# A change to a kernel

A Trainium2 kernel in Tile. Each change is traced through the code before it is run; then its result is given, and at the end why.

## The inputs

From the reference program:

~~~python
D_MODEL = 1024
BATCH = 1
SEQ = 128
DEPTH = 2
DEC_BATCH = 1
DEC_SEQ = 1024
PAST_LEN = 256
GRID_W = 64
N_EVEN = (DEPTH + 1) // 2
N_ODD = DEPTH // 2
HALF = D_MODEL // 2
S5_P = 16
S5_G = HALF // S5_P
S5_N = 64
S5_DT_MIN = 0.001
S5_DT_MAX = 0.1
DA_DK = 64
DA_DV = 2 * DA_DK
DA_HEADS = HALF // DA_DV
ROPE_THETA = 10000.0
ROPE_F = DA_DK // 4
Q_BLOCK = 128
SC_WIDTH = 3
LRU_WIDTH = HALF
LRU_BLOCKS = 8
LRU_BS = LRU_WIDTH // LRU_BLOCKS
LRU_CONV = 4
LRU_C = 8.0
D_FF = 2816
FFN_CONV = 3
AB_IN = 4 * HALF
CD_IN = 3 * HALF + 2 * LRU_WIDTH
EPS = 1e-6
kernel_name = "hybrid_s5_diffattn_shortconv_rglru_dit_step"
~~~

The reference program's inputs, by name, type and shape:

~~~text
x_prompt: float32 [1, 128, 1024]
x_sample: float32 [1, 1024, 1024]
cache_attn_k: float32 [1, 1, 256, 4, 2, 64]
cache_attn_v: float32 [1, 1, 256, 4, 128]
state_s5: float32 [1, 1, 2, 2, 32, 64]
state_rglru: float32 [1, 1, 2, 512]
c: float32 [1, 1024]
c_ctx: float32 [1024]
w_mod: float32 [2, 1024, 6144]
b_mod: float32 [2, 6144]
norm_g: float32 [2, 4, 1024]
w_in_ab: float32 [1, 1024, 2048]
w_out_ab: float32 [1, 1024, 1024]
s5_lam_re: float32 [1, 2, 32, 64]
s5_lam_im: float32 [1, 2, 32, 64]
s5_log_dt: float32 [1, 2, 32]
s5_b: float32 [1, 2, 2, 32, 64, 16]
s5_c: float32 [1, 2, 2, 32, 16, 64]
s5_d: float32 [1, 512]
s5_w_glu: float32 [1, 512, 512]
s5_b_glu: float32 [1, 512]
da_lam: float32 [1, 4, 64]
da_g: float32 [1, 128]
w_in_cd: float32 [1, 1024, 2560]
w_out_cd: float32 [1, 1024, 1024]
sc_conv_w: float32 [1, 3, 512]
lru_conv_w: float32 [1, 4, 512]
lru_conv_b: float32 [1, 512]
lru_w_a: float32 [1, 2, 8, 64, 64]
lru_b_a: float32 [1, 2, 512]
lru_w_x: float32 [1, 2, 8, 64, 64]
lru_b_x: float32 [1, 2, 512]
lru_lam: float32 [1, 2, 512]
ffn_w_up: float32 [2, 1024, 5632]
ffn_conv_w: float32 [2, 3, 5632]
ffn_conv_b: float32 [2, 5632]
ffn_w_down: float32 [2, 2816, 1024]
~~~

## The kernel

This version passes the check below. Parts that the changes do not touch are left out, as marked.

~~~python
import itertools
import math
from contextlib import ExitStack
import numpy as np
import concourse.bass as bass
import concourse.tile as tile
from concourse import mybir
F32 = mybir.dt.float32
F32R = mybir.dt.float32r
AF = mybir.ActivationFunctionType
OP = mybir.AluOpType
AX = mybir.AxisListType
PSUM = bass.MemoryType.PSUM
DRAM = bass.MemoryType.DRAM
T = 1152
TS = 1024
NT = 9
D = 1024
NFB = 22
# ... lines 20 to 27 stand in the diff
    pos = np.stack([(t // 64).astype(np.float32), (t % 64).astype(np.float32)])
    d = np.arange(128) % 64
    ang = pos[d // 32] * inv[d % 16][:, None]
    ang = ang.astype(np.float32)
    sign = np.where((d % 32) // 16 == 0, -1.0, 1.0).astype(np.float32)[:, None]
    rope = np.stack([np.cos(ang), np.sin(ang) * sign]).astype(np.float32)
# ... lines 34 to 44 left out
class K:
    def __init__(self, tc, a, o, ctx):
        self.tc, self.nc, self.a, self.o = tc, tc.nc, a, o
        self.P = lambda name, bufs, **kw: tc.tile_pool(name=name, bufs=bufs, **({} if kw.get("space") == DRAM else {"reuse_waits": "tile"}), **kw)
        self.dram = {}
        self.lastw, self.wdma = None, []
        P = lambda name, bufs, **kw: ctx.enter_context(self.P(name, bufs, **kw))
        self.dr = P("dr", 1, space=DRAM)
        self.cst = P("cst", 1)
        self._n = 0
    def nm(self, s="t"):
        self._n += 1
        return f"{s}_{self._n}"
    def scratch(self, name, shape):
        if name not in self.dram:
            self.dram[name] = self.dr.tile(list(shape), F32, name=name)
        return self.dram[name]
    def const(self, shape, name, dt=F32):
        return self.cst.tile(list(shape), dt, name=name)
    def sm(self, shape, name="sm"):
        n = int(np.prod(shape[1:]))
        return self.small.tile(list(shape), F32, tag=f"{name}{n}", name=name)
    def mm3(self, ps, xs, ys, first=True, last=True):
# ... lines 68 to 76 left out
    def split(self, raw, shape, eng=None):
        nc = self.nc
        hi = self.whi.tile(shape, F32R, tag="whi", name=self.nm("whi"))
        nc.scalar.activation(hi, raw, AF.Copy)
        lo = self.w.tile(shape, F32R, tag="w", name=self.nm("wlo"))
        (eng or nc.vector).tensor_tensor(lo, raw, f(hi), op=OP.subtract)
        return hi, lo
    def split_w(self, src, shape, eng=None):
        raw = self.wr.tile(shape, F32, tag="wr", name=self.nm("wr"))
# ... lines 86 to 90 left out
        return self.split(raw, shape, eng)
    def wcol(self, w, c0):
        return self.split_w(w[:, c0:c0 + 128].rearrange("(k p) c -> p k c", p=128), [128, 8, 128])
    def setup(self):
        nc, a = self.nc, self.a
        self.misc = self.const([128, 290], "misc")
        nc.sync.dma_start(self.misc, a["c_misc"])
        self.id = self.misc[:, 0:128]
        self.eye16 = self.misc[0:16, 128:144]
        self.sgn = self.misc[:, 144:145]
        self.rmask = self.misc[:, 146:290]
        self.mhalf = self.const([128, 1], "mhalf")
        nc.vector.memset(self.mhalf, -0.5)
        self.ones = self.const([128, 1], "ones")
# ... lines 105 to 116 stand in the diff
        v = self.sm([128, m], name + "v")
        nc.gpsimd.tensor_scalar(v[:p], ss, 1.0 / n, EPS, op0=OP.mult, op1=OP.add)
        r = self.sm([128, m], name)
        mh = self.mhalf[:p] if m == 1 else self.mhalf[:p].to_broadcast([p, m])
        nc.gpsimd.tensor_tensor(r[:p], v[:p], mh, op=OP.pow)
        return r[:p]
    def silu_cols(self, psp, tmp):
        nc, a = self.nc, self.a
        raw = tmp.tile([16, 128], F32, name="craw")
        nc.sync.dma_start(raw[0:8], a["c"].rearrange("o (k p) -> (o k) p", p=128))
        nc.sync.dma_start(raw[8:16], a["c_ctx"].rearrange("(k p) -> k p", p=128))
        act = tmp.tile([16, 128], F32, name="cact")
        nc.scalar.activation(act, raw, AF.Silu)
        ps = psp.tile([128, 16], F32, tag="pt", name="silps")
# ... lines 131 to 134 left out
    def finish_row(self, ps, l, j, h0, w, rowp, tag, col=None):
        nc, a = self.nc, self.a
        bufs = {"bufs": 2} if tag == "V" else {}
# ... lines 138 to 140 left out
        nc.vector.tensor_tensor(r, ps, bm, op=OP.add)
# ... lines 142 to 152 left out
            t = psp.tile([128, n, 2], F32, tag="ps", name=self.nm("mct"))
# ... lines 154 to 156 left out
    def rows(self, l, j):
        return self.scratch(f"rows{l}{j}", [2, D])
    def mod_pe(self, l, js, psp, rowp, tag, cols=None):
        nc, a = self.nc, self.a
        for j in js:
            for h in range(2):
                ps = psp.tile([2, 512], F32, tag="ps", name=self.nm("mps"))
                for q in range(4):
                    wt = self.wr.tile([128, 2, 512], F32, tag="wr", name=self.nm("wm"))
# ... lines 166 to 185 left out
    def mod_dve(self, l, j, h0, w, pool, psp, pstag, rowp, tag):
        nc, a = self.nc, self.a
        acc = [pool.tile([128, w], F32, tag="macc", bufs=2, name=self.nm("macc")) for _ in range(2)]
        for k in range(8):
            wt = pool.tile([128, w], F32, tag="mw", bufs=3, name=self.nm("mw"))
# ... lines 191 to 197 left out
        ps = psp.tile([128, w], F32, tag=pstag, name=self.nm("mps"))
        for v in range(2):
            hi = pool.tile([128, w], F32R, tag="mw", bufs=3, name=self.nm("mhi"))
            nc.scalar.activation(hi, acc[v], AF.Copy)
            lo = pool.tile([128, w], F32R, tag="mw", bufs=3, name=self.nm("mlo"))
# ... lines 203 to 206 left out
    def table(self, pool, tag, l, j, v, c0=0, w=D):
        nc = self.nc
        t = pool.tile([128, w], F32, tag=tag, name=self.nm(f"tab{l}{j}{v}_"))
        nc.scalar.dma_start(t, self.rows(l, j)[v:v + 1, c0:c0 + w].to_broadcast([128, w]))
        return t
    def sumsq(self, y, junk, n=""):
        nc = self.nc
        w = D // len(y)
        ss = self.sm([128, len(y)], "ss" + n)
        for i, p in enumerate(y):
            nc.scalar.activation(junk[:, i * w:i * w + w], p, AF.Square, accum_out=ss[:, i:i + 1])
        if len(y) == 2:
            s1 = self.sm([128, 1], "s1" + n)
            nc.vector.tensor_tensor(s1, ss[:, 0:1], ss[:, 1:2], op=OP.add)
            return s1
        return ss
    def post(self, x, y, tmp, ga):
        nc = self.nc
        w = D // len(y)
        rs = self.rstd(self.sumsq(y, tmp if self.junk is None else self.junk), D)
        for i, p in enumerate(y):
# ... lines 228 to 251 stand in the diff
        wh, wl = W
        for i0, i1 in ch:
            ps = psp.tile([128, 512], F32, tag=tag, name=self.nm("pps"))
            o = ps[:, :i1 - i0]
            self.mm3(o, [(wh[:, k, :], wl[:, k, :]) for k in range(8)],
                     [(hh[:, k, i0:i1], hl[:, k, i0:i1]) for k in range(8)])
            use(o, i0, i1)
    def tp(self, shape):
        n = int(np.prod(shape[1:]))
        if self.tpt is None or self.tpo + n > self.STn:
            self.tpt = self.ST.tile([128, self.STn], F32, tag=self.STt, name=self.nm("tp"))
            self.tpo = 0
        v = self.tpt[:shape[0], self.tpo:self.tpo + n]
# ... lines 265 to 268 left out
    def tt(self, a, b, op, out=None, eng=None):
        if out is None:
            out = self.tp(a.shape)
        (eng or self.nc.vector).tensor_tensor(out, a, b, op=op)
        return out
    def mul(self, a, b, out=None):
        return self.tt(a, b, OP.mult, out)
    def add(self, a, b, out=None):
# ... lines 277 to 279 left out
    def ts(self, a, s0, s1=None, op0=OP.mult, op1=OP.add, out=None):
# ... lines 281 to 287 left out
    def expm1(self, x, one=0.0):
# ... lines 289 to 294 left out
        c1 = 0.693359375
# ... lines 296 to 314 left out
        t1 = self.mul(ai, bi)
        t2 = self.mul(ar, bi)
        t3 = self.mul(ai, br)
# ... lines 318 to 326 left out
        C = lambda shape, name: self.s5c.tile(list(shape), F32, name=name)
        def cols(dst, src, rows=32):
# ... lines 329 to 351 left out
        c1 = float(np.float32(6.28125))
# ... lines 353 to 359 left out
        sh = self.tp([128, 32])
        nc.scalar.activation(sh, ang, AF.Sin, scale=0.5)
        cm = self.ts(self.mul(sh, sh), -2.0)
        cs = self.ts(cm, 1.0, None, OP.add)
# ... lines 364 to 387 left out
        for _ in range(3):
# ... lines 389 to 402 left out
        self.ts(ui, self.sgn, None, out=self.Li[:, 0])
# ... lines 404 to 422 left out
        lo = slice(64, 128)
        self.ini, self.rin = C([128, 2, 32], "ini"), C([128, 2, 32], "rin")
        nc.vector.tensor_copy(self.ini, self.h0)
        t0, t1, t2, t3 = (self.tp([128, 32]) for _ in range(4))
# ... lines 427 to 434 left out
        ps = psp.tile([16, 32], F32, tag="p5", bufs=2, name="dps")
# ... lines 436 to 438 left out
    def s5_prep(self, b, psp):
        nc, a = self.nc, self.a
        G_ = 4
        g0 = G_ * b
        L = lambda shape, n: self.SL.tile(list(shape), F32, tag="L", name=self.nm(n))
        Q = lambda tag, shape: self.SP.tile(list(shape), F32, tag=tag, bufs={"et": 2, "b": 5, "d": 4}[tag], name=self.nm(tag))
        V, G = nc.vector, nc.gpsimd
        pb = lambda x, w: x[:, :, g0:g0 + G_].rearrange("q i g -> q g i")[:, :, :, None].to_broadcast([128, G_, w, 16])
        E = [L([128, G_, 144], "E") for _ in range(2)]
# ... lines 448 to 483 left out
        cc, bb = (x[:, :, g0 % 8:g0 % 8 + 4] for x in self.ccbb)
        ca = [self.SC.tile([128, G_, 10, 16], F32, tag=f"ca{r}", bufs=2, name=self.nm("ca")) for r in range(2)]
        bc = lambda x, n: x[:, :, None, :].to_broadcast([128, G_, n, 16])
        for r, x0, x1, op in ((0, 0, 1, OP.add), (1, 1, 0, OP.subtract)):
# ... lines 488 to 512 left out
        M = L([128, G_, 128], "M")
        for j in range(8):
            nc.scalar.dma_start(M[j * 16:j * 16 + 16], kt[:, :, (7 - j) * 16:(7 - j) * 16 + 128])
        W = self.SC.tile([128, G_, 2, 128], F32, tag="W", bufs=2, name=self.nm("W"))
        for r, x1, op in ((0, 1, OP.subtract), (1, 0, OP.add)):
# ... lines 518 to 526 left out
    def s5_main(self, b, tabs, psp):
        nc = self.nc
        ca, M, W, E = tabs
        G_ = 4
        g0 = G_ * b
        fb, f0 = divmod(g0, 8)
        S = lambda shape, n: self.ST.tile(list(shape), F32, tag="S", name=self.nm(n))
        V, G = nc.vector, nc.gpsimd
        lo, up = slice(64, 128), slice(0, 64)
        u = self.U[fb][:, f0:f0 + G_]
        R = S([128, G_, 144], "R")
# ... lines 538 to 551 left out
        G.tensor_tensor(x[0], x[0], x[1], op=OP.add)
        V.tensor_tensor(x[2], x[2], x[3], op=OP.subtract)
# ... lines 554 to 594 left out
        V = nc.vector
        fin = self.ST.tile([128, 2, 32], F32, tag="S", name="fin")
        t = self.ST.tile([128, 4, 32], F32, tag="S", name="fint4")
        for sl, m, add0, add1 in ((slice(0, 64), 4, OP.subtract, OP.add), (slice(64, 128), 0, OP.add, OP.subtract)):
# ... lines 599 to 603 left out
        ps = psp.tile([64, 128], F32, tag="p5", bufs=2, name="finps")
# ... lines 605 to 617 left out
        Y, G = {}, {}
        blocks = [(q, k) for q in range(4) for k in range(4)]
        def load(i):
            if i < 16:
                q, k = blocks[i]
                y = tile("y", NY)
                nc.sync.dma_start(y.rearrange("p (j c) -> p j c", j=8), ys[k, :, :, q * 36:q * 36 + 36])
                Y[i] = y.rearrange("p (j c) -> p c j", j=8)
        def split(i):
            if i < 16:
                h, l = G[i] = tile("g", NG, F32R), tile("g", NG, F32R)
                pin(nc.scalar.activation(v(h), Y[i], AF.Copy))
                pin((nc.vector if i >= NG // 2 else nc.gpsimd).tensor_tensor(v(l), Y[i], f(v(h)), op=OP.subtract))
# ... lines 631 to 640 left out
        raws, W = [], []
# ... lines 642 to 699 left out
        sh, sc = cols
# ... lines 701 to 719 left out
            hh = big.tile([128, 8, T], F32R, tag="big", name="hh")
            hl = big.tile([128, 8, T], F32R, tag="big", name="hl")
# ... lines 722 to 744 left out
                u = QT.tile([128, 8, 144], F32, tag="U", bufs=2, name=self.nm("u"))
# ... lines 746 to 776 left out
    def ctx_kv(self, psp):
        nc, a = self.nc, self.a
        QT = self.QT
# ... lines 780 to 783 left out
            ps = psp.tile([128, 2, 128], F32, tag="ps", name=self.nm("ckps"))
            for b in range(2):
                nc.tensor.transpose(ps[:, b], ck[:, b, h * 128:h * 128 + 128], self.id)
            o = QT.tile([128, 2, 256], F32, tag="V", bufs=2, name=self.nm("cko"))
# ... lines 788 to 791 left out
        cv = QT.tile([128, 2, 512], F32, tag="Q", name="cv")
# ... lines 793 to 795 left out
        nc.vector.tensor_tensor(cv, cv, ch, op=OP.subtract)
        for x, y in ((0, ch), (1, cv)):
            nc.sync.dma_start(vh[x, 0:256].rearrange("(b t) e -> t b e", t=128), y)
    def qkv_v(self, hh, hl, psp):
        nc, a = self.nc, self.a
        QT = self.QT
# ... lines 802 to 809 left out
                ps = psp.tile([128, 512], F32, tag="ps", name=self.nm("vps"))
# ... lines 811 to 813 left out
                v = QT.tile([128, 2, 256], F32, tag="V", bufs=2, name=self.nm("v"))
# ... lines 815 to 819 left out
                    v = QT.tile([128, 2, 256], F32, tag="V", bufs=2, name=self.nm("v"))
                    nc.scalar.activation(v[:, 0], ps[:, :256], AF.Copy)
                    nc.sync.dma_start(self.o["o_v"][0, 0].rearrange("t h e -> t (h e)")[:, cs], v[:, 0])
    def qkv_qk(self, hh, hl, psp, fill):
        nc, a = self.nc, self.a
        QT = self.QT
# ... lines 826 to 840 left out
                    tp = psp.tile([128, 128], F32, tag="ps", name=self.nm("nkps"))
                    nc.tensor.transpose(tp, r[:, TS:T], self.id)
                    nk = QT.tile([128, 2, 256], F32, tag="V", bufs=2, name=self.nm("nk"))
# ... lines 844 to 876 left out
    def attn(self):
# ... lines 878 to 880 left out
        with ExitStack() as ctx:
            P = lambda name, bufs, **kw: ctx.enter_context(self.P(name, bufs, **kw))
# ... lines 883 to 934 left out
                A = u.A[m] = psA.tile([128, 1536], F32, tag="A", name=self.nm("sA"))
# ... lines 936 to 970 left out
            def H(u, b, act):
                if b in groups(u):
                    k = min(4, u.n // 128 - b)
                    vh, vl = (x[:, b:b + k, u.i * 128:u.i * 128 + 128] for x in u.w)
                    if act:
                        pin(nc.scalar.activation(vh, u.wf[b][:, :k], AF.Copy))
                    else:
                        pin(nc.vector.tensor_copy(vh, u.wf[b][:, :k]))
                    late = u in us[-2:]
                    pin((nc.vector if late else nc.gpsimd).tensor_tensor(vl, u.wf[b][:, :k], f(vh), op=OP.subtract))
            def sums(u, sp):
                for j, b in enumerate(u.qb):
                    pin(nc.tensor.matmul(sp[:, j:j + 1], o2[u.h][:, b * 128:b * 128 + 128], self.ones, start=True, stop=True))
# ... lines 984 to 1015 left out
                of = osb.tile([128, 258], F32, tag="of", name=self.nm("of"))
# ... lines 1017 to 1064 left out
            S(us[0], 1)
            S(us[1], 0)
            for k in range(N + 3):
                do(M, k, 1)
                do(M, k + 1, 0)
                do(E, k, 1)
# ... lines 1071 to 1077 stand in the diff
                if k == N - 1:
                    hctx[2].close()
                    hctx[0].close()
                    wo = self.mctx.enter_context(self.P("wo", 7, side="right"))
                    raws = self.out_raw(a["w_out_ab"][0], (4, 5, 6, 7, 0, 1, 2, 3), [(wo, "wo", D)])
                    raws = itertools.chain([next(raws) for _ in range(7)], raws)
                    g = lambda n=1: [next(glu, None) for _ in range(n)]
                    self.psG = self.mctx.enter_context(self.P("psG", 4, space=PSUM, side="right"))
                do(W_, k - 1, 0)
                do(T_, k - 1, 4)
                do(C, k, 0)
                do(H, k - 2, 8, False)
                do(C, k, 1)
                do(H, k - 2, 0, False)
# ... lines 1092 to 1118 left out
    def rows_cols(self, srcs, psp, tag, out):
        nc = self.nc
        done = 0
        rows = []
# ... lines 1123 to 1126 left out
            r = self.mid.tile([128, 128], F32, tag="mid", name=self.nm("rows"))
# ... lines 1128 to 1138 left out
    def out_raw(self, w_out, ks, places, prev=None):
        for n, k in enumerate(ks):
            p, t, w = places[n % len(places)]
            raw = [p.tile([128, w], F32, tag=t, name=self.nm("wo")) for _ in range(D // w)]
# ... lines 1143 to 1146 left out
            yield k, raw, w
    def out_split(self, raws, W, sigs=None):
        nc = self.nc
        C = self.C1.tile([128, 8, D], F32R, tag="C1", name=self.nm("Wo"))
        for n, (k, raw, w) in enumerate(raws):
            if k < 4:
                hi, lo = (p.tile([128, D], F32R, tag=t, name=self.nm("wo")) for p, t in ((self.whi, "whi"), (self.w, "w")))
            else:
                hi, lo = C[:, k * 2 - 8], C[:, k * 2 - 7]
            for i, r in enumerate(raw):
                h, l = (x[:, i * w:i * w + w] for x in (hi, lo))
                ins = nc.scalar.activation(h, r, AF.Copy)
                if sigs:
                    self.behind(ins, sigs(n))
# ... lines 1161 to 1167 stand in the diff
        ysc = self.scratch(f"y{l}", [8, 128, T])
        for t in range(NT):
            ts = slice(t * 128, t * 128 + 128)
            if l == 0:
                rb = self.rsb.tile([128, 4, 128], F32, tag="rb", name=self.nm("rb"))
                nc.sync.dma_start(rb, self.scratch("rs", [4, NT, 128])[None, :, t].to_broadcast([128, 4, 128]))
            yr = self.mid.tile([128, 8, 128], F32, tag="mid", name=self.nm("yr"))
            kept = keep if t == 0 else {}
            runs = [slice(s, min([k for k in kept if k > s] + [8])) for s in range(8) if s not in kept and (s == 0 or s - 1 in kept)]
            for s in runs:
                nc.sync.dma_start(yr[:, s], ysc[s, :, ts].rearrange("k p t -> p k t"))
            x = self.mid.tile([128, D], F32, tag="mid", name=self.nm("x"))
            i = nc.sync.dma_start(x, xin(t))
            if t == 0:
                self.behind(i, self.lastw)
            yh, yl = (self.mid.tile([128, 8, 128], F32R, tag="mid", name=self.nm(n)) for n in ("yh", "yl"))
            if l == 0:
                nc.vector.scalar_tensor_tensor(yr[:, 4:8], yr[:, 4:8], self.dag, rb, op0=OP.mult, op1=OP.mult)
            for s, y in [(s, yr[:, s]) for s in runs] + [(k, y[:, ts]) for k, y in kept.items()]:
                nc.scalar.activation(yh[:, s], y, AF.Copy)
                nc.vector.tensor_tensor(yl[:, s], y, f(yh[:, s]), op=OP.subtract)
            ps = [self.ps.tile([128, 512], F32, tag="ps", name=self.nm("ops")) for _ in range(2)]
            groups = [[0, 1, 2], [4, 5, 6], [3, 7]] if l and t < 2 else [range(8)]
            for ks in groups:
                for h in range(2):
                    sl = slice(h * 512, h * 512 + 512)
                    self.mm3(ps[h], [(yh[:, k], yl[:, k]) for k in ks], [[x[:, sl] for x in W[k]] for k in ks],
                             first=ks[0] == 0, last=ks[-1] == 7)
# ... lines 1196 to 1202 stand in the diff
        nc = self.nc
        w_up, w_down = self.a["ffn_w_up"][l], self.a["ffn_w_down"][l]
        cst = self.cvc[l]
        pend = []
        for fb in range(NFB):
            mh = self.mid.tile([128, T], F32R, tag="mid", name=self.nm("mh"))
            ml = self.mid.tile([128, T], F32R, tag="mid", name=self.nm("ml"))
            W = [self.wcol(w_up, b * 128) for b in (fb, NFB + fb)]
            for c, (i0, i1, o0, o1) in enumerate(CHF):
                no = o1 - o0
                g = []
                for s in range(2):
                    b = fb + s * NFB
                    cw = [cst[:, j * 44 + b:j * 44 + b + 1] for j in range(4)]
                    cc = self.cv.tile([128, 386], F32, tag="cv", name=self.nm("cc"))
# ... lines 1218 to 1251 left out
            if back:
                self.mod_piece(*back.pop(0))
        self.down(pend, acc, w_down)
    def down(self, grp, acc, w_down):
        nc = self.nc
        W = [self.split_w(w_down[fb * 128:(fb + 1) * 128, :], [128, D], nc.gpsimd) for _, _, fb in grp]
        for t in range(NT):
            ts = slice(t * 128, t * 128 + 128)
            for h in range(2):
                ps = self.pd.tile([128, 512], F32, tag="pd", name=self.nm("dps"))
                sl = slice(h * 512, h * 512 + 512)
                self.mm3(ps, [(mh[:, ts], ml[:, ts]) for mh, ml, _ in grp], [(wh[:, sl], wl[:, sl]) for wh, wl in W])
                if grp[0][2] == 0:
# ... lines 1265 to 1271 stand in the diff
            x = p.tile([128, D], F32, tag=g, name=self.nm("x"))
            nc.sync.dma_start(x, xin[t * 128:t * 128 + 128])
# ... lines 1274 to 1299 stand in the diff
        z = self.exp(self.ts(ay, -1.0))
        d = self.ts(z, 2.0, None, OP.add)
        self.nc.vector.reciprocal(d, d)
        w = self.mul(z, d)
        w2 = self.mul(w, w)
        p = self.ts(w2, 1.0 / 17, 1.0 / 15)
        for n in range(13, 0, -2):
            p = self.mul(p, w2, p)
            p = self.ts(p, 1.0 / n, None, OP.add, out=p)
        p = self.mul(p, w, p)
        y = self.ts(y, 0.0, 8.0, OP.max, OP.mult)
        p = self.ts(p, 16.0, out=p)
        return self.add(p, y)
    def mixer1(self, hh, hl):
        nc, a = self.nc, self.a
        V, A = nc.vector, nc.scalar
        w = a["w_in_cd"][0]
        cc = self.lruc
# ... lines 1318 to 1320 left out
        M = lambda dt=F32, n="t": self.mid.tile([128, T], dt, tag="mid", name=self.nm(n))
        def tap(out, src, wc, d):
            for s, e in SEG:
                o0, o1 = s + max(0, -d), e - max(0, d)
                V.scalar_tensor_tensor(out[:, o0:o1], src[:, o0 + d:o1 + d], wc, out[:, o0:o1], op0=OP.mult, op1=OP.add)
        keep = {}
# ... lines 1327 to 1329 left out
        def P(c0, use):
            self.proj(self.wcol(w, c0), hh, hl, self.ps, "ps", CH, use)
# ... lines 1332 to 1342 left out
            L = self.C1.tile([128, 6, T], F32, tag="C1", name=self.nm("L"))
# ... lines 1344 to 1395 left out
        ps = self.pt.tile([128, 512], F32, tag="pt", name="lfps")
# ... lines 1397 to 1401 left out
    def lru_consts(self):
# ... lines 1403 to 1411 left out
        self.ts(c8, 0.5, out=self.hc)
        self.ts(c8, -1.0, out=self.nc8)
        self.lfin = self.const([128, 8], "lfin")
    def gate_w(self, j):
        nc, a = self.nc, self.a
        raw = self.wr.tile([128, 4, 128], F32, tag="wr", name=self.nm("lwr"))
        nc.gpsimd.memset(raw, 0.0)
        for d in range(2):
            for s, nme in enumerate(("lru_w_a", "lru_w_x")):
                for q in range(2):
                    nc.scalar.dma_start(raw[q * 64:q * 64 + 64, d * 2 + s, q * 64:q * 64 + 64], a[nme][0, d, j * 2 + q])
        return self.split(raw, [128, 4, 128])
    def phase_c(self, late):
        nc, a = self.nc, self.a
        with ExitStack() as ctx:
# ... lines 1427 to 1435 stand in the diff
                next(glu, None)
# ... lines 1437 to 1463 stand in the diff
                self.ffn(0, hh, hl, acc, back)
            assert not back
            self.junk = P("junk", 1).tile([128, D], F32, name="junk")
            GA = lambda l: [[self.table(self.whi, "whi", l, 5, 0)], [self.table(self.cv, "cv", l, 5, 1, h, 512) for h in (0, 512)]]
# ... lines 1468 to 1484 stand in the diff
            self.silu_cols(p, tmp)
        self.phase_a()
        self.late = ExitStack()
        self.phase_c(self.attn())
_INS = ["x_prompt", "x_sample", "cache_attn_k", "cache_attn_v", "state_s5", "state_rglru", "c", "c_ctx", "w_mod", "b_mod",
        "norm_g", "w_in_ab", "w_out_ab", "s5_lam_re", "s5_lam_im", "s5_log_dt", "s5_b", "s5_c", "s5_d", "s5_w_glu",
        "s5_b_glu", "da_lam", "da_g", "w_in_cd", "w_out_cd", "sc_conv_w", "lru_conv_w", "lru_conv_b", "lru_w_a", "lru_b_a",
        "lru_w_x", "lru_b_x", "lru_lam", "ffn_w_up", "ffn_conv_w", "ffn_conv_b", "ffn_w_down"]
_OUTS = {"o_yp": (1, 128, 1024), "o_ys": (1, 1024, 1024), "o_k": (1, 1, 128, 4, 2, 64), "o_v": (1, 1, 128, 4, 128),
         "o_s5": (1, 1, 2, 2, 32, 64), "o_lru": (1, 1, 2, 512)}
def kernel(**inputs):
    import concourse.bacc as _bacc
    from concourse.bass_utils import run_bass_kernel_spmd as _run
# ... lines 1498 to 1506 left out
    return tuple(r.results[0][n] for n in _OUTS)
~~~

## The check

Each version is built for the chip and then run in the instruction-level simulator with its race detector on. The run must end, and the outputs must be finite and agree with the reference within bounds. A version can fail by a data race, a semaphore race, a deadlock, NaN or inf, wrong values, a read of memory that it has not written, or a refusal by the build. The simulator fills memory that was never written with NaN and refuses most reads of bytes that still belong to an earlier tile. Tile gives a tile its slot at its first write; tiles of one tag take their slots in the order in which the code first writes them, while other ready work may be reordered; a deadlock over slots is found when the kernel is built.

## Change 1, to the kernel above

~~~diff
--- before.py
+++ after.py
@@ -20,8 +20,82 @@
 EPS = 1e-6
 CH = ((0, 384), (384, 768), (768, 1152))
 CHF = ((0, 386, 0, 385), (384, 770, 385, 769), (768, 1152, 769, 1152))
+HT = T // 2
 def f(ap):
     return ap.bitcast(F32)
+def two(ap):
+    return ap.rearrange("p (c j) -> p c j", j=HT // 2)
+class Whole:
+    def __init__(self, hh, hl):
+        self.h = hh, hl
+    def put(self, k, t, q, ps, sc, sh):
+        nc = k.nc
+        h = k.cv.tile([128, 4, 128], F32, tag="cv", name=k.nm("h"))
+        for i in range(4):
+            b = q * 4 + i
+            nc.scalar.activation(h[:, i], ps[:, i], AF.Identity, scale=sc[:, b:b + 1], bias=sh[:, b:b + 1])
+        hv, lv = (x[:, q * 4:q * 4 + 4, t * 128:t * 128 + 128] for x in self.h)
+        nc.vector.tensor_copy(hv, h)
+        nc.gpsimd.tensor_tensor(lv, h, f(hv), op=OP.subtract)
+class Blocks:
+    def __init__(self, k):
+        new = lambda tag, n, dt=F32R: k.big.tile([128, 4, HT], dt, tag=tag, name=k.nm(n))
+        self.raw, self.lo, self.hi = {}, {}, {}
+        self.raw["11"] = new("r11", "b11", F32)
+        for x in ("T1", "T2"):
+            self.lo[x], self.hi[x] = new(x + "l", x + "l"), new(x + "h", x + "h")
+        for x in ("12", "22", "21"):
+            self.raw[x] = new("r" + x, "b" + x, F32)
+    def put(self, k, t, q, ps, sc, sh):
+        nc = k.nc
+        V, G, A = nc.vector, nc.gpsimd, nc.scalar
+        for n in range(2):
+            c0, c1 = max(t * 128, n * HT), min(t * 128 + 128, n * HT + HT)
+            if c0 < c1:
+                for i in range(4):
+                    b = q * 4 + i
+                    A.activation(self.raw["12"[q] + "12"[n]][:, i, c0 - n * HT:c1 - n * HT], ps[:, i, c0 - t * 128:c1 - t * 128],
+                                 AF.Identity, scale=sc[:, b:b + 1], bias=sh[:, b:b + 1])
+        if t * 128 + 128 > HT and q:
+            cs = slice(max(t * 128 - HT, 0), t * 128 + 128 - HT)
+            R = lambda x: self.raw[x][:, :, cs]
+            t1, t2 = (k.cv.tile([128, 4, 128], F32, tag="cv", name=k.nm("t"))[:, :, :cs.stop - cs.start] for _ in range(2))
+            V.tensor_tensor(t1, R("12"), R("11"), op=OP.subtract)
+            V.tensor_tensor(t2, R("22"), t1, op=OP.subtract)
+            for x, s, e in (("T2", t2, V), ("T1", t1, G)):
+                h, l = self.hi[x][:, :, cs], self.lo[x][:, :, cs]
+                A.activation(h, s, AF.Copy)
+                e.tensor_tensor(l, s, f(h), op=OP.subtract)
+    def rest(self, k):
+        nc = k.nc
+        V, G, A = nc.vector, nc.gpsimd, nc.scalar
+        new = lambda n, tag=None: (k.big if tag else k.big2).tile([128, 4, HT], F32R, tag=tag or "big2", name=k.nm(n))
+        def split(x, src, e):
+            for i in range(4):
+                A.activation(self.hi[x][:, i], src[i], AF.Copy)
+                e.tensor_tensor(self.lo[x][:, i], src[i], f(self.hi[x][:, i]), op=OP.subtract)
+        raw = {x: [r[:, i] for i in range(4)] for x, r in self.raw.items()}
+        temp = lambda: [t[:, i] for t in [k.mid.tile([128, 2, HT], F32, tag="cc", bufs=4, name=k.nm("tf")) for _ in range(2)] for i in range(2)]
+        self.hi["11"], self.lo["11"] = new("h11"), new("l11")
+        split("11", raw["11"], V)
+        t3 = temp()
+        for i in range(4):
+            G.tensor_tensor(t3[i], raw["22"][i], raw["12"][i], op=OP.subtract)
+        self.hi["22"], self.lo["22"] = new("h22"), new("l22", "r12")
+        split("22", raw["22"], V)
+        t4 = temp()
+        for i in range(4):
+            V.tensor_tensor(t4[i], raw["21"][i], f(self.hi["T2"][:, i]), op=OP.subtract)
+        self.hi["21"], self.lo["21"] = new("h21", "r22"), new("l21", "r11")
+        split("21", raw["21"], G)
+        self.hi["T3"], self.lo["T3"] = new("T3h"), new("T3l")
+        split("T3", t3, V)
+        for i in range(4):
+            V.tensor_tensor(t4[i], t4[i], f(self.lo["T2"][:, i]), op=OP.subtract)
+        self.hi["T4"], self.lo["T4"] = new("T4h"), new("T4l")
+        split("T4", t4, V)
+    def __getitem__(self, x):
+        return self.hi[x], self.lo[x]
 def host_constants():
     inv = np.float32(10000.0) ** (-np.arange(16, dtype=np.float32) / np.float32(16))
     t = np.arange(TS)
@@ -105,12 +179,6 @@
         nc.vector.memset(self.ones, 1.0)
         self.epsc = self.const([128, 1], "epsc")
         nc.vector.memset(self.epsc, EPS)
-        self.sel = []
-        for v in range(2):
-            s = self.const([128, 128], f"sel{v}", F32R)
-            nc.vector.memset(f(s), 0.0)
-            nc.vector.memset(f(s[:, v:v + 1]), 1.0)
-            self.sel.append(s)
     def rstd(self, ss, n, name="rs"):
         nc = self.nc
         p, m = ss.shape
@@ -228,24 +296,17 @@
             sl = slice(i * w, i * w + w)
             nc.vector.tensor_tensor(tmp[:, sl], p, ga[:, sl], op=OP.mult)
         nc.vector.scalar_tensor_tensor(x, tmp, rs, x, op0=OP.mult, op1=OP.add)
-    def pre(self, t, x, tmp, cols, hh, hl):
+    def pre(self, t, x, tmp, cols, H):
         nc = self.nc
         sc, sh = (c[:, int(t == 8)] for c in cols)
         rs = self.rstd(self.sumsq([x], tmp, "q"), D, "q")
         nc.vector.tensor_scalar(tmp, x, rs, None, op0=OP.mult)
-        ts = slice(t * 128, t * 128 + 128)
         for q in range(2):
             ps = self.pt.tile([128, 4, 128], F32, tag="pt", name=self.nm("tps"))
-            h = self.cv.tile([128, 4, 128], F32, tag="cv", name=self.nm("h"))
             for i in range(4):
                 b = q * 4 + i
                 nc.tensor.transpose(ps[:, i], tmp[:, b * 128:(b + 1) * 128], self.id)
-            for i in range(4):
-                b = q * 4 + i
-                nc.scalar.activation(h[:, i], ps[:, i], AF.Identity, scale=sc[:, b:b + 1], bias=sh[:, b:b + 1])
-            hv = hh[:, q * 4:q * 4 + 4, ts]
-            nc.vector.tensor_copy(hv, h)
-            nc.gpsimd.tensor_tensor(hl[:, q * 4:q * 4 + 4, ts], h, f(hv), op=OP.subtract)
+            H.put(self, t, q, ps, sc, sh)
     def xsrc(self, t):
         return self.a["x_sample"][0, t * 128:(t + 1) * 128, :] if t < 8 else self.a["x_prompt"][0]
     def proj(self, W, hh, hl, psp, tag, ch, use):
@@ -1071,7 +1132,6 @@
                 do(S, k + 1, 1)
                 if us[k + 1:] and us[k + 1].h == 2 and us[k + 1].c == 4:
                     hctx[1].close()
-                    self.rsb = self.late.enter_context(self.P("rsb", 1, side="right"))
                     self.mctx = self.late.enter_context(ExitStack())
                     glu = self.glu(self.mctx.enter_context(self.P("gp", 1, side="right")), pin)
                     next(glu)
@@ -1161,7 +1221,7 @@
                 nc.vector.tensor_tensor(l, r, f(h), op=OP.subtract)
             W[k] = hi, lo
             yield
-    def mixer_out(self, l, W, xin, xout, hh, hl, keep={}):
+    def mixer_out(self, l, W, xin, xout, H, keep={}):
         nc = self.nc
         ga = [self.table(self.C2, "C2", l, 2, 0), self.table(self.whi, "whi", l, 2, 1)]
         cols = self.mod_cols(l, (4, 3), self.nrm, "n", self.pt, "pt", 2)
@@ -1196,7 +1256,7 @@
             tmp = self.nrm.tile([128, D], F32, tag="n", name=self.nm("tmp"))
             self.post(x, ps, tmp, ga[t == 8])
             nc.sync.dma_start(xout[ts], x)
-            self.pre(t, x, tmp, cols, hh, hl)
+            self.pre(t, x, tmp, cols, H)
     def mod_piece(self, l, j, h0, w=256):
         self.mod_dve(l, j, h0, w, self.mp, self.pt, "pt", self.rp, "r")
     def ffn(self, l, hh, hl, acc, back):
@@ -1265,7 +1325,7 @@
                     nc.vector.tensor_copy(acc[t][:, sl], ps)
                 else:
                     nc.vector.tensor_tensor(acc[t][:, sl], acc[t][:, sl], ps, op=OP.add)
-    def ffn_end(self, acc, xin, ga, out=None, xout=None, cols=None, hh=None, hl=None):
+    def ffn_end(self, acc, xin, ga, xout, cols, H):
         nc = self.nc
         for t in range(NT):
             p, g = (self.wr, "wr") if t % 2 else (self.nrm, "n")
@@ -1274,26 +1334,201 @@
             y = acc[t]
             rs = self.rstd(self.sumsq([y], self.junk), D)
             g = ga[t == 8]
-            if out and t == 8:
-                zs = []
-                for i in range(2):
-                    z = self.cv.tile([128, 512], F32, tag="cv", name=self.nm("z"))
-                    nc.vector.tensor_tensor(z, y[:, i * 512:i * 512 + 512], g[0][:, i * 512:i * 512 + 512] if len(g) == 1 else g[i], op=OP.mult)
-                    zs.append(z)
-                for i in range(2):
-                    sl = slice(i * 512, i * 512 + 512)
-                    nc.vector.scalar_tensor_tensor(x[:, sl], zs[i], rs, x[:, sl], op0=OP.mult, op1=OP.add)
-                    nc.sync.dma_start(out(t)[:, i * 512:i * 512 + 512], x[:, i * 512:i * 512 + 512])
-                if out is None:
-                    self.pre(t, x, y, cols, hh, hl)
-                continue
             for i, p in enumerate(g):
                 sl = slice(i * D // len(g), (i + 1) * D // len(g))
                 nc.vector.scalar_tensor_tensor(y[:, sl], y[:, sl], rs, p, op0=OP.mult, op1=OP.mult)
             nc.vector.tensor_tensor(y, y, x, op=OP.add)
-            nc.sync.dma_start(out(t) if out else xout[t * 128:t * 128 + 128], y)
-            if out is None:
-                self.pre(t, y, x, cols, hh, hl)
+            nc.sync.dma_start(xout[t * 128:t * 128 + 128], y)
+            self.pre(t, y, x, cols, H)
+    def pair(self, raw, eng, pool, tag, bufs=None):
+        p = pool.tile([128, 2] + list(raw.shape)[1:], F32R, tag=tag, name=self.nm("wp"), **({"bufs": bufs} if bufs else {}))
+        self.nc.scalar.activation(p[:, 0], raw, AF.Copy)
+        eng.tensor_tensor(p[:, 1], raw, f(p[:, 0]), op=OP.subtract)
+        return p
+    def up(self, l, H, early):
+        nc = self.nc
+        V, G, A = nc.vector, nc.gpsimd, nc.scalar
+        w_up = self.a["ffn_w_up"][l]
+        tt = lambda e, o, x, y, op: e.tensor_tensor(o, x, y, op=op)
+        wt = lambda tag, bufs: self.wr.tile([128, 8, 128], F32, tag=tag, bufs=bufs, name=self.nm("w" + tag))
+        W2 = HT // 2
+        class Fb:
+            pass
+        fbs = [Fb() for _ in range(NFB)]
+        def load(n):
+            u = fbs[n]
+            u.g, u.v = wt("g", 2), wt("v", 2)
+            for r, b in ((u.v, NFB + n), (u.g, n)):
+                nc.sync.dma_start(r, w_up[:, b * 128:b * 128 + 128].rearrange("(k p) c -> p k c", p=128))
+        def sums(n, part):
+            u = fbs[n]
+            if part == 0:
+                u.s = wt("s", 1)
+                u.w = {"11": u.g[:, 0:4], "12": u.g[:, 4:8], "21": u.v[:, 0:4], "22": u.v[:, 4:8], "S1": u.s[:, 0:4], "S2": u.s[:, 4:8]}
+                w = u.w
+                tt(G, w["S1"], w["21"], w["22"], OP.add)
+                tt(G, w["S2"], w["S1"], w["11"], OP.subtract)
+            else:
+                w = u.w
+                tt(G, w["12"], w["12"], w["S2"], OP.subtract)
+                tt(G, w["21"], w["11"], w["21"], OP.subtract)
+        PRODS = (("S2", "T2", G), ("S1", "T1", V), ("11", "11", V), ("S4", "22", G), ("12", "21", V), ("S3", "T3", V), ("22", "T4", V))
+        def split(n, i):
+            u = fbs[n]
+            if i == 0:
+                u.s = wt("s", 1)
+                w = u.w = {"11": u.g[:, 0:4], "12": u.g[:, 4:8], "21": u.v[:, 0:4], "22": u.v[:, 4:8], "S1": u.s[:, 0:4], "S2": u.s[:, 4:8]}
+                tt(G, w["S1"], w["21"], w["22"], OP.add)
+                tt(G, w["S2"], w["S1"], w["11"], OP.subtract)
+            u.p[i] = self.pair(u.w[PRODS[i][0]], PRODS[i][2], self.wr, "p", 3)
+            if i == 1:
+                w = u.w
+                w["S4"], w["S3"] = w["S2"], w["21"]
+                tt(G, w["S4"], w["12"], w["S2"], OP.subtract)
+                tt(G, w["S3"], w["11"], w["21"], OP.subtract)
+        def prod(n, i):
+            u = fbs[n]
+            x = PRODS[i][1]
+            ps = u.bank[i] = self.bank2("sps")
+            y = H[x]
+            steps = [(u.p[i][:, w, k], y[j][:, k]) for k in range(4) for w, j in ((0, 0), (0, 1), (1, 0))]
+            for m, (w, z) in enumerate(steps):
+                for c in range(2):
+                    nc.tensor.matmul(ps[:, c, :W2], w, z[:, c * W2:c * W2 + W2], start=m == 0, stop=m == len(steps) - 1)
+        def evict(n, i):
+            u = fbs[n]
+            ps = u.bank[i][:, :, :W2]
+            new = lambda tag, m: self.mid.tile([128, 2, HT], F32, tag=tag, bufs=2, name=self.nm(m))
+            if i == 1:
+                X, U = new("xu", "X"), new("xu", "U")
+                u.x, u.y, u.u2, u.u3 = two(X[:, 0]), two(X[:, 1]), two(U[:, 0]), two(U[:, 1])
+                A.activation(u.y, ps, AF.Copy)
+            elif i == 2:
+                A.activation(u.x, ps, AF.Copy)
+                tt(V, u.u2, u.x, u.bank[0][:, :, :W2], OP.add)
+                u.C = [new("C", "C")]
+                u.c11, u.c12 = two(u.C[0][:, 0]), two(u.C[0][:, 1])
+                tt(G, u.c12, u.u2, u.y, OP.add)
+            elif i == 3:
+                tt(V, u.c12, u.c12, ps, OP.add)
+            elif i == 4:
+                tt(V, u.c11, u.x, ps, OP.add)
+            elif i == 5:
+                tt(V, u.u3, u.u2, ps, OP.add)
+                u.C.append(new("C", "C"))
+                tt(G, two(u.C[1][:, 1]), u.u3, u.y, OP.add)
+            elif i == 6:
+                tt(V, two(u.C[1][:, 0]), u.u3, ps, OP.add)
+        order = [(0, i) for i in range(6)]
+        for n in range(1, NFB):
+            order += [(n, 0), (n - 1, 6)] + [(n, i) for i in range(1, 6)]
+        order.append((NFB - 1, 6))
+        for u in fbs:
+            u.p, u.bank = {}, {}
+        load(0)
+        load(1)
+        split(0, 0)
+        split(0, 1)
+        rests = []
+        for m, (n, i) in enumerate(order):
+            if m + 2 < len(order):
+                split(*order[m + 2])
+            prod(n, i)
+            if m == 0:
+                H.rest(self)
+            if i == 5:
+                rests.append(self.up_rest(l, n, fbs[n].C))
+            if rests and next(rests[0], 1):
+                rests.pop(0)
+            evict(n, i)
+            if i == 6 and n + 2 < NFB:
+                load(n + 2)
+            if m == len(order) - 2:
+                early()
+        for r in rests:
+            for _ in r:
+                pass
+    def up_rest(self, l, fb, C):
+        nc = self.nc
+        cst = self.cvc[l]
+        g = []
+        def row(s):
+            b = fb + s * NFB
+            cw = [cst[:, j * 44 + b:j * 44 + b + 1] for j in range(4)]
+            src = C[s].rearrange("p n c -> p (n c)")
+            cc = self.mid.tile([128, T], F32, tag="cc", bufs=4, name=self.nm("cc"))
+            g.append(cc)
+            nc.scalar.activation(cc, src, AF.Identity, bias=cw[3], scale=cw[1])
+            yield
+            for j, d in ((0, -1), (2, 1)):
+                for s0, s1 in ((0, TS), (TS, T)):
+                    o0, o1 = s0 + max(0, -d), s1 - max(0, d)
+                    nc.vector.scalar_tensor_tensor(cc[:, o0:o1], src[:, o0 + d:o1 + d], cw[j], cc[:, o0:o1], op0=OP.mult, op1=OP.add)
+                yield
+        yield from row(0)
+        nc.scalar.activation(g[0], g[0], AF.Gelu_apprx_tanh)
+        yield from row(1)
+        h, m = g
+        nc.vector.tensor_tensor(m, h, m, op=OP.mult)
+        nc.scalar.activation(h.bitcast(F32R), m, AF.Copy)
+        nc.gpsimd.tensor_tensor(m, m, h, op=OP.subtract)
+        for x, y in enumerate((h, m)):
+            nc.sync.dma_start(self.scratch(f"m{l}", [2, NFB, 128, T])[x, fb], y)
+        yield
+    GROUPS = (range(0, 8), range(8, 15), range(15, 22))
+    def down_w(self, l, fb):
+        nc = self.nc
+        raw = self.wrd.tile([128, D], F32, tag="wr", name=self.nm("wr"))
+        nc.sync.dma_start(raw, self.a["ffn_w_down"][l, fb * 128:fb * 128 + 128])
+        pool, tag = (self.wd0, "wd0") if fb < 4 or 15 <= fb < 19 else (self.wd1, "wd1")
+        self.Wd[fb] = self.pair(raw, nc.gpsimd if fb % 2 else nc.vector, pool, tag)
+    def down_rows(self, l, gi, t):
+        m = self.scratch(f"m{l}", [2, NFB, 128, T])
+        fbs = self.GROUPS[gi]
+        mt = self.dm.tile([128, 2, len(fbs), 128], F32R, tag="dm", name=self.nm("mt"))
+        for x in range(2):
+            self.nc.gpsimd.dma_start(mt[:, x], m[x, fbs[0]:fbs[-1] + 1, :, t * 128:t * 128 + 128].rearrange("f p t -> p f t"))
+        return mt
+    def down2(self, l, rows, finish):
+        nc = self.nc
+        W, acc = self.Wd, []
+        todo = list(range(8, NFB))
+        for fb in range(4, 8):
+            self.down_w(l, fb)
+        for gi, fbs in enumerate(self.GROUPS):
+            n = len(fbs)
+            for ts in ((0, 1),) + tuple((t,) for t in range(2, NT)) if gi == 0 else tuple((t,) for t in range(NT)):
+                mts = [rows.pop((gi, t)) if (gi, t) in rows else self.down_rows(l, gi, t) for t in ts]
+                pss = [self.bank2("dps") for _ in ts]
+                for i, fb in enumerate(fbs):
+                    for ps, mt in zip(pss, mts):
+                        for j, (x, y) in enumerate(((0, 0), (1, 0), (0, 1))):
+                            for h in range(2):
+                                nc.tensor.matmul(ps[:, h], mt[:, x, i], W[fb][:, y, h * 512:h * 512 + 512],
+                                                 start=i == 0 and j == 0, stop=i == n - 1 and j == 2)
+                for t, ps in zip(ts, pss):
+                    pv = ps.rearrange("p h c -> p (h c)")
+                    if gi == 0:
+                        acc.append(self.acc.tile([128, D], F32, tag="acc", name=self.nm("acc")))
+                        nc.scalar.activation(acc[t], pv, AF.Copy)
+                    else:
+                        nc.vector.tensor_tensor(acc[t], acc[t], pv, op=OP.add)
+                    if todo and todo[0] < self.GROUPS[min(gi + 1, 2)][-1] + 1:
+                        self.down_w(l, todo.pop(0))
+                    if gi == 2:
+                        finish(t, acc[t], pv)
+    def bank2(self, name):
+        return self.ps.tile([128, 2, 512], F32, tag="ps", name=self.nm(name))
+    def ffn_fin(self, t, y, junk, xin, ga, out):
+        nc = self.nc
+        x = self.wrd.tile([128, D], F32, tag="wr", name=self.nm("x"))
+        nc.sync.dma_start(x, xin)
+        rs = self.rstd(self.sumsq([y], junk), D)
+        for i in range(2):
+            sl = slice(i * 512, i * 512 + 512)
+            nc.vector.scalar_tensor_tensor(y[:, sl], y[:, sl], rs, ga[:, sl], op0=OP.mult, op1=OP.mult)
+            nc.vector.tensor_tensor(y[:, sl], y[:, sl], x[:, sl], op=OP.add)
+            nc.sync.dma_start(out[:, sl], y[:, sl])
     def softplus_c(self, lamc):
         y = self.ts(lamc, -1.0)
         ay = self.tt(y, lamc, OP.max)
@@ -1427,9 +1662,25 @@
             P = lambda name, bufs, **kw: ctx.enter_context(self.P(name, bufs, **kw))
             self.cst = P("cst2", 1)
             self.small = P("smallc", 4)
-            self.A = P("A", 1)
-            self.C1, self.wr, self.w, self.whi, self.C2 = P("C1", 1), P("wr", 2), P("w", 4), P("whi", 5), P("C2", 1)
-            self.cv, self.nrm = P("cv", 4), P("nrm", 2)
+            with ExitStack() as rctx:
+                with ExitStack() as lctx:
+                    rows = self.layers(late, lctx, rctx)
+                P = lambda name, bufs, **kw: rctx.enter_context(self.P(name, bufs, **kw))
+                self.wd1, self.acc = P("wd1", 11), P("acc", 9)
+                self.ps = P("psd", 4, space=PSUM)
+                ga = []
+                def finish(t, y, junk):
+                    if t == 0:
+                        ga.extend(self.table(self.wrd, "wr", 1, 5, v) for v in range(2))
+                    self.ffn_fin(t, y, junk, self.x3[t * 128:t * 128 + 128], ga[t == 8],
+                                 self.o["o_ys"][0, t * 128:t * 128 + 128] if t < 8 else self.o["o_yp"][0])
+                self.down2(1, rows, finish)
+    def layers(self, late, fctx, rctx):
+        nc, a = self.nc, self.a
+        with ExitStack() as ctx:
+            P = lambda name, bufs, **kw: ctx.enter_context(self.P(name, bufs, **kw))
+            self.wr, self.cv, self.w, self.C1 = P("wr", 2), P("cv", 4), P("w", 4), P("C1", 1)
+            self.mid, self.nrm, self.whi, self.C2 = P("mid", 6), P("nrm", 2), P("whi", 5), P("C2", 1)
             glu, raws = late
             W = {}
             for _ in self.out_split(raws, W, lambda n: self.sigs[n]):
@@ -1437,27 +1688,37 @@
             for _ in glu:
                 pass
             self.mctx.close()
-            self.mid = P("mid", 6)
-            self.B = P("B", 1)
+            self.late.close()
+            hctx = ctx.enter_context(ExitStack())
+            PR = lambda name, bufs: hctx.enter_context(self.P(name, bufs, side="right"))
+            self.A, self.B = PR("A", 1), PR("B", 1)
             self.ps = P("ps", 4, space=PSUM)
             self.pd = P("pd", 2, space=PSUM)
             self.pt = P("pt", 2, space=PSUM)
             self.ST, self.STt, self.STn = self.mid, "mid", T
             x1, x2, x3 = (self.scratch(n, [T, D]) for n in ("x1", "x2", "x3"))
+            self.x3 = x3
             H = lambda: (self.A.tile([128, 8, T], F32R, tag="A", name=self.nm("hh")),
                          self.B.tile([128, 8, T], F32R, tag="B", name=self.nm("hl")))
             def ACC():
                 a8 = self.C1.tile([128, 8, D], F32, tag="C1", name=self.nm("acc"))
                 a1 = self.C2.tile([128, D], F32, tag="C2", name=self.nm("acc"))
                 return [a8[:, t] for t in range(8)] + [a1]
-            self.cvc = [self.const([128, 176], f"cvc{l}") for l in range(2)]
+            c0 = P("c0", 1)
+            self.sel = []
+            for v in range(2):
+                s = c0.tile([128, 128], F32R, name=f"sel{v}")
+                nc.vector.memset(f(s), 0.0)
+                nc.vector.memset(f(s[:, v:v + 1]), 1.0)
+                self.sel.append(s)
+            self.cvc = [p.tile([128, 176], F32, name=f"cvc{l}") for l, p in enumerate((c0, self.cst))]
             for l in range(2):
                 cw = a["ffn_conv_w"][l].rearrange("j c -> (j c)")
                 self.rows_cols([(cw, 132), (a["ffn_conv_b"][l], 44)], self.pt, "pt", self.cvc[l])
             self.junk = None
             hh, hl = H()
-            self.mixer_out(0, W, self.xsrc, x1, hh, hl)
-            self.late.close()
+            with self.P("rsb", 1) as self.rsb:
+                self.mixer_out(0, W, self.xsrc, x1, Whole(hh, hl))
             acc = ACC()
             back = [(0, 5, h) for h in range(0, D, 256)] + [(1, j, h) for j in (1, 0, 2, 4, 3, 5) for h in range(0, D, 256)]
             with self.P("mp", 1) as self.mp, self.P("rp", 2) as self.rp:
@@ -1468,17 +1729,32 @@
             hh, hl = H()
             ga = GA(0)
             cols = self.mod_cols(1, (1, 0), self.nrm, "n", self.pt, "pt", 2)
-            self.ffn_end(acc, x1, ga, None, x2, cols, hh, hl)
+            self.ffn_end(acc, x1, ga, x2, cols, Whole(hh, hl))
             self.tpt = None
             self.lru_consts()
             keep = self.mixer1(hh, hl)
-            hh, hl = H()
+            hctx.close()
+            bctx = rctx.enter_context(ExitStack())
+            self.big = bctx.enter_context(self.P("big", 1, side="right"))
             for _ in self.out_split(self.out_raw(a["w_out_cd"][0], range(8), [(self.nrm, "n", D)] * 2 + [(self.cv, "cv", 512)] * 2 + [(self.C2, "C2", D), (self.wr, "wr", D)] + [(self.nrm, "n", D)] * 2, self.wdma[-3]), W):
                 pass
-            self.mixer_out(1, W, lambda t: x2[t * 128:t * 128 + 128], x3, hh, hl, keep)
-            acc = ACC()
-            self.ffn(1, hh, hl, acc, [])
-            self.ffn_end(acc, x3, GA(1), lambda t: self.o["o_ys"][0, t * 128:t * 128 + 128] if t < 8 else self.o["o_yp"][0])
+            H = Blocks(self)
+            self.mixer_out(1, W, lambda t: x2[t * 128:t * 128 + 128], x3, H, keep)
+        P = lambda name, bufs, **kw: fctx.enter_context(self.P(name, bufs, **kw))
+        self.wr, self.mid, self.big2 = P("wru", 1), P("midu", 1), P("big2", 7)
+        self.ps = P("psu", 4, space=PSUM)
+        rows = {}
+        def early():
+            bctx.close()
+            R = lambda name, bufs: rctx.enter_context(self.P(name, bufs, side="right"))
+            self.wrd, self.wd0, self.dm = R("wrd", 4), R("wd0", 4), R("dm", 3)
+            self.Wd = {}
+            for i in range(4):
+                self.down_w(1, i)
+                if i < 2:
+                    rows[0, i] = self.down_rows(1, 0, i)
+        self.up(1, H, early)
+        return rows
     def program(self):
         self.setup()
         with self.P("pts", 1, space=PSUM) as p, self.P("tmp", 1) as tmp:
~~~

### Trace

1. The diff, in order.
- `HT = 576`; `two`; `Whole.put`; `Blocks` (pool `big`, tags r11, T1l/h, T2l/h, r12, r22, r21, one slot each; pool `big2`, 7 slots; `cc` temporaries).
- `setup` loses `self.sel`; `pre` calls `H.put`.
- `rsb` leaves `attn`; `mixer_out` takes `H`.
- `ffn_end` keeps only the intermediate form.
- New `pair`, `up`, `up_rest`, `down_w`, `down_rows`, `down2`, `bank2`, `ffn_fin`.
- `phase_c` is split: `layers` moves A and B to the right side, adds `c0`, and closes `late` earlier.

2. Are all columns of `Blocks` written? At t=4, n=0 gives c0=512, c1=576 and `ps[:, i, 0:64]`. n=1 gives 576..640, block columns 0:64 from `ps[..64:128]`. At t=8, n=1 gives 448:576. T1 and T2 run for q=1 and t>=4 with cs 0:64, 64:192, ..., 448:576. Each reads r11 at cs, and r11 is full after t=4, whose own cs is only 0:64. The q=0 part of "12" precedes q=1. Every byte has a writer.

3. Is the algebra right? Weights: 11/12 are the gate's k halves, 21/22 the value's. S1=21+22, S2=S1-11, S4=12-S2, S3=11-21. Activations: T1=B12-B11, T2=B22-T1, T3=B22-B12, and t4=B21-T2hi-T2lo, the negative of the usual T4. Evictions: y=S1T1, x=P11, u2=x+S2T2; C12=u2+y+S4·B22; C11=x+12·B21; u3=u2+S3T3; C22=u3+y; C21=u3+22·t4. The sign turn in t4 is matched by the addition. It is the seven-product form, and it closes.

4. Does an in-place overwrite lose an operand? `w["S4"]` overwrites S2 after the pair of S2. `w["S3"]` overwrites 21, which no product uses alone. `12` keeps its own bytes. The unused `sums` is never called. In `rest`, l22 takes r12 after t3 read it; h21 takes r22 after t3 and the split of 22; l21 takes r11 after the split of 11. `big2` receives h11, l11, h22, T3h, T3l, T4h, T4l: exactly seven.

5. Weight rotation: the splits run two ahead, so pairs m, m+1 and m+2 are live in three `p` slots. `s` has one slot: its last reader for n-1 is the pair at i=3, before `split(n,0)`. `load(n+2)` comes after `split(n,6)`, so two slots each of g and v suffice.

6. PSUM: `bank2` takes two banks, four buffers, eight banks. `bank[0]` is held only until i=2. For n+1, (n+1,0), (n,6), (n+1,1) and (n+1,2) fill the four, and (n,6) and (n+1,1) are evicted at once. An output is 288 columns, or 512 in `down2`, within one bank. Its `start=m == 0` goes to each bank's first matmul, with one group per bank, which meets the Trainium skill's PSUM page on clearing bits. VectorE takes one PSUM input in each eviction, and GpSimd takes only SBUF operands.

7. The `up_rest` pace: seven yields per block and an eighth call that only pops, against seven products per block. Block 0 starts at (0,5) and pops at (1,5). Block 1 starts at (2,0) and pops at (3,0). Block 2 starts at (2,6). The lag grows by one call per block. Can it read early? Row 1 begins with the fourth call, for block 0 at (1,1), after `evict(0,6)`; later blocks are only later. No early read.

8. Does the lag close a slot cycle? `C` has two slots; C0(n+1) is first written at evict (n+1,2) and needs C0(n)'s last tap, which for larger n stands later in the code. That tap needs C0(n), a cc slot and engine time. C1(n) comes from (n,5) and (n,6), both before C0(n+1). The cc tiles are first written in block order, after t3 and t4. Nothing in the tap depends on C0(n+1), so it is ready work which may pass the held write. No cycle among dependencies appears; the remaining risk is a scheduler that will not pass it.

9. xu: X(n+1) and U(n+1) are created at evict (n+1,1), after evict(n,6) read u3 of U(n). Good.

10. `early` runs at index len-2, (21,5). Products 0 to 4, which use T1, T2, 22 and 21, are emitted; (21,6) reads T4 in `big2`. `big` is 8×9216=73728 bytes; its successors are wrd 16384, wd0 32768 and dm 24576, also 73728. The rows read then are fb 0..7; 148 calls have finished 18 blocks. Later blocks drain before `down2`.

11. `mt` is F32R and its source F32. The Trainium skill's DMA page says a cast during DMA needs GpSimd, and `gpsimd.dma_start` issues it.

12. `down2`: wd0 holds 0..3, then 15..18; wd1 holds 4..14 in eleven slots, then 19..21 over 4..6. Blocks 15 onward load during group 1, when group 0 is finished. Loads: seven within nine trips each. `wrd`: two `ga` tables leave two slots for x. `ffn_fin` squares into `pv`, PSUM fp32, after the add read it.

13. Space in `up`: wru 8192+8192+4096+12288=32768; midu 9216+9216+18432=36864; big2 64512; big 73728; total 207872. Against about 212,800, about 5,000 bytes remain. Known residents: misc 1160, three [128,1] constants at 96 padded, cvc1 704; together 1960, leaving 3160 for `small` and the LRU constants. Those shapes are partly left out. Each [128,1] small tag costs 128 over four slots, so eight cost 1024. It looks tight but fitting. `down2`: 90112+36864+73728=200704, easier.

14. `sel` is now created in `layers`, before `mod_piece`. Whether a hidden line in `attn` or phase A uses `sel` is not printed. `rsb` is opened before `mixer_out(0)`, its only printed user. `cvc[1]` stays in cst2, alive in `up`. PSUM pools of `layers` close before psu opens, and psu before psd.

15. Weighing: no printed line gives a certain failure. The riskiest new access is the reuse of the two `C` slots under the growing lag, closed by the tap's independence from the held write. Next come the space left in `up` and the hidden users of `sel`. The forecast is a pass, with a slot deadlock or a build refusal as the alternatives.

Verdict before the run: it passes the check (chance of passing: 68 in 100).

### Result

The version passed the check. It also gave the right result on a Trainium2 chip.

## Why change 1 passed

A near version deadlocked:

~~~text
DeadlockException: Deadlock detected!
Tile wp_3535_25464 (needed by I-25465, InstActivation from kernel.py::1345) is waiting for a slot of tag 'wd0' of pool 'dm' (bufs=3); all of that tag's slots are held by wp_3527_25443, wp_3530_25451, wp_3533_25459.
Tile mt_3568_25818 (needed by I-25819, InstDMACopy from kernel.py::1492) is waiting for a slot of tag 'dm' of pool 'wd0' (bufs=4); all of that tag's slots are held by mt_3528_25446, mt_3531_25454, mt_3558_25700, mt_3563_25759.
[cut]
~~~

From that version to this one (the hunks that bear on the fault; 3 others are left out):

~~~diff
--- before.py
+++ after.py
@@ -1745,10 +1743,10 @@
         P = lambda name, bufs, **kw: fctx.enter_context(self.P(name, bufs, **kw))
         self.wr, self.mid, self.big2 = P("wru", 1), P("midu", 1), P("big2", 7)
-        self.ps = P("psu", 1, space=PSUM)
+        self.ps = P("psu", 4, space=PSUM)
         rows = {}
         def early():
             bctx.close()
             R = lambda name, bufs: rctx.enter_context(self.P(name, bufs, side="right"))
-            self.wrd, self.dm, self.wd0 = R("wrd", 4), R("wd0", 4), R("dm", 3)
+            self.wrd, self.wd0, self.dm = R("wrd", 4), R("wd0", 4), R("dm", 3)
             self.Wd = {}
             for i in range(4):
~~~

The easiest break is in `early()`, where three pools are opened and bound to attributes by position. Group 0 multiplies with `W[0]` to `W[7]`. `down_w` puts blocks 0 to 3 in `self.wd0`, and none can be released before group 0's last row tile. So four slots are needed. `self.wrd, self.wd0, self.dm = R("wrd", 4), R("wd0", 4), R("dm", 3)` gives them. Three `dm` slots hold the rows of t=0 and t=1 plus one ahead, each freed after its own matmuls.

The near version binds `self.dm` to the pool named wd0 and `self.wd0` to the pool named dm. Its message shows this: tag 'wd0' of pool 'dm' (bufs=3), held by wp_3527_25443, wp_3530_25451 and wp_3533_25459. With mt_3528 and mt_3531 between them, the numbers follow the order of the loop in `early()`: these are blocks 0 to 2, and wp_3535_25464 is block 3. Row tiles fill the four slots of pool 'wd0' and mt_3568_25818 waits too, because the matmuls that would free anything need the missing weight. The rule, that more tiles are live together than the tag has slots, comes from the code and the message. The other printed difference, `P("psu", 1, space=PSUM)` against 4, is not named by the message; three more hunks are not printed.

The trace in hindsight. The forecast was right. Step 12 decides it: "wd0 holds 0..3" in four slots, with 4 to 14 in the eleven of `wd1`. It never set the order of names against the pools in `early()`, nor counted the three `dm` slots against the paired t=0 and t=1.

Step 13 is false by a little: "together 1960, leaving 3160". With 32-byte padding, `misc` takes 1184, so 1984, which leaves about 3,000 of the about 5,000.

Recounted and true: 154 products, `early` at index 152, 148 calls for 18 blocks, sums 207872, 73728 and 200704.

Step 13's small tiles and step 14's hidden users of `sel` rested on left-out lines; step 8 rested on the scheduler passing a held write. The build and run settle all three.

To carry over. When a change opens several pools in one tuple assignment, match each name to its pool and `bufs` by position. Then count the tiles of each tag that one accumulation group keeps live before any can be released.
